# A change to a kernel

A Trainium2 kernel in Tile. Each change is traced through the code before it is run; then its result is given, and at the end why.

## The inputs

From the reference program:

~~~python
D_MODEL = 1024
BATCH = 1
SEQ = 128
DEPTH = 1
DEC_BATCH = 1
DEC_SEQ = 1024
PAST_LEN = 128
GRID_W = 64
D_RNN = 1024
N_LRU_HEADS = 4
LRU_HEAD_DIM = D_RNN // N_LRU_HEADS
LRU_C = 8.0
CONV_W = 4
CONV_LEFT = 2
CONV_RIGHT = 1
D_FNET = 512
N_FNET_GROUPS = 8
FNET_GROUP_DIM = D_FNET // N_FNET_GROUPS
N_IN = 2 * D_RNN + D_FNET + 2 * D_MODEL
D_FF = ((8 * D_MODEL + 3 * 256 - 1) // (3 * 256)) * 256
EPS = 1e-6
kernel_name = "hybrid_rglru_fnet_diffusion_step"
_drawn_inputs = setup_inputs
def setup_inputs(seed: int = 0) -> dict:
    key = jax.random.key(seed)
    ks = jax.random.split(key, 26)
    f32 = jnp.float32
    nrm = lambda k, s, sc: jax.random.normal(k, s, f32) * sc
    u = jax.random.uniform(ks[15], (DEPTH, 2, D_RNN), f32, minval=0.9, maxval=0.999)
    a0 = u ** (1.0 / LRU_C)
    lru_lambda = jnp.log(a0) - jnp.log1p(-a0)
    return {
        "x_prompt": nrm(ks[0], (BATCH, SEQ, D_MODEL), 1.0),
        "x_sample": nrm(ks[1], (DEC_BATCH, DEC_SEQ, D_MODEL), 1.0),
        "state_lru": nrm(ks[2], (DEC_BATCH, DEPTH, 2, D_RNN), 0.5),
        "c": nrm(ks[3], (DEC_BATCH, D_MODEL), 1.0),
        "c_ctx": nrm(ks[4], (D_MODEL,), 1.0),
        "norm1_g": 1.0 + nrm(ks[5], (DEPTH, D_MODEL), 0.02),
        "norm2_g": 1.0 + nrm(ks[6], (DEPTH, D_MODEL), 0.02),
        "ada_w": nrm(ks[7], (DEPTH, D_MODEL, 6 * D_MODEL), 0.02),
        "ada_b": nrm(ks[8], (DEPTH, 6 * D_MODEL), 0.02),
        "w_in": nrm(ks[9], (DEPTH, D_MODEL, N_IN), D_MODEL ** -0.5),
        "b_in": nrm(ks[10], (DEPTH, N_IN), 0.02),
        "conv_w": nrm(ks[11], (DEPTH, CONV_W, D_RNN), CONV_W ** -0.5),
        "conv_b": nrm(ks[12], (DEPTH, D_RNN), 0.02),
        "lru_wa": nrm(ks[13], (DEPTH, 2, N_LRU_HEADS, LRU_HEAD_DIM, LRU_HEAD_DIM), LRU_HEAD_DIM ** -0.5),
        "lru_ba": nrm(ks[14], (DEPTH, 2, D_RNN), 0.02),
        "lru_wx": nrm(ks[16], (DEPTH, 2, N_LRU_HEADS, LRU_HEAD_DIM, LRU_HEAD_DIM), LRU_HEAD_DIM ** -0.5),
        "lru_bx": nrm(ks[17], (DEPTH, 2, D_RNN), 0.02),
        "lru_lambda": lru_lambda,
        "w_lru_out": nrm(ks[18], (DEPTH, D_RNN, D_MODEL), D_RNN ** -0.5),
        "w_fnet_out": nrm(ks[19], (DEPTH, D_FNET, D_MODEL), D_FNET ** -0.5),
        "w_out": nrm(ks[20], (DEPTH, D_MODEL, D_MODEL), D_MODEL ** -0.5),
        "ffn_w_in": nrm(ks[21], (DEPTH, D_MODEL, 2 * D_FF), D_MODEL ** -0.5),
        "ffn_w_out": nrm(ks[22], (DEPTH, D_FF, D_MODEL), D_FF ** -0.5),
        "final_g": 1.0 + nrm(ks[23], (D_MODEL,), 0.02),
    }
def setup_inputs(seed=0):
    import zlib
    import numpy as np
    out = dict(_drawn_inputs(seed))
    spreads = {}
    factors = {'norm1_g': 4.608, 'norm2_g': 7.801, 'lru_ba': 8.0, 'lru_bx': 7.469, 'final_g': 2.907}
    for name, (base, spread) in spreads.items():
        noise = np.random.default_rng([zlib.crc32(name.encode()), seed]).standard_normal(out[name].shape)
        drawn = base * np.exp(spread * noise) if base else spread * noise
        out[name] = __import__('jax').numpy.asarray(drawn.astype(out[name].dtype))
    for name, factor in factors.items():
        out[name] = (out[name] * factor).astype(out[name].dtype)
    return out
~~~

## The kernel

This version passes the check below. Parts that the changes do not touch are left out, as marked.

~~~python
import math
import sys
from contextlib import ExitStack
import numpy as np
import concourse.bass as bass
import concourse.tile as tile
from concourse import mybir
from concourse._compat import with_exitstack
F32 = mybir.dt.float32
F32R = mybir.dt.float32r
AF = mybir.ActivationFunctionType
ALU = mybir.AluOpType
PSUM = bass.MemoryType.PSUM
DRAM = bass.MemoryType.DRAM
P = 128
D = 1024
KD = D // P
LAT = 1024
CTX = 128
T = LAT + CTX
CH = T // 3
H = T // 2
# ... lines 23 to 30 stand in the diff
EPS = 1e-6
NT = 33
MARGIN = 2.0
_VECS = [("n1g", 8), ("n2g", 8), ("fg", 8), ("b_in", 36), ("cw", 32), ("cb", 8), ("ba", 16), ("bx", 16),
         ("lam", 16), ("st", 16), ("ada_b", 48), ("c", 16)]
# ... lines 36 to 40 left out
    return ap.rearrange("p (c n) -> p c n", c=3)
class Step:
    def __init__(self, t, pe, post=None, pieces=(), pre=None, before=None, quiet=False):
        self.t, self.pe, self.post, self.pieces, self.pre, self.before = t, pe, post, list(pieces), pre, before
        self.quiet, self.after = quiet, None
# ... lines 46 to 52 stand in the diff
    lp = ctx.enter_context(tc.tile_pool(name="lp", bufs=4))
    tp = ctx.enter_context(tc.tile_pool(name="tp", bufs=NT))
    sm = ctx.enter_context(tc.tile_pool(name="sm", bufs=2))
    psa = ctx.enter_context(tc.tile_pool(name="psa", bufs=2, space=PSUM))
    dr = ctx.enter_context(tc.tile_pool(name="dr", bufs=1, space=DRAM))
    pools, open_pools = {}, {}
    def open_pool(key, *defs, **kw):
        for g in reversed(open_pools.pop(key, [])):
            g.__exit__(None, None, None)
        gs = [tc.tile_pool(name=n, bufs=b, reuse_waits="tile", **kw) for n, b in defs]
        for (n, _), g in zip(defs, gs):
            pools[n.rstrip("0123456789")] = g.__enter__()
        open_pools[key] = gs
    def close_pools():
        for key in list(open_pools):
            open_pool(key)
    scope = {"w": 0}
    def scope_w(n):
        scope["w"] = n
        open_pool("w", *([("wraw%d" % n, 4), ("who%d" % n, 5)] if n == 1 else [("wraw%d" % n, 3), ("whl%d" % n, 3)]))
# ... lines 73 to 75 left out
    held = []
# ... lines 77 to 79 left out
    def TT(name, dt=F32, shape=(P, T)):
        t = tp.tile(list(shape), dt, name=name, tag="T")
        held.append(t)
        return t
    def LL(name, shape=(P, T)):
        return lp.tile(list(shape), F32, name=name, tag="L")
    def Z(name="z"):
        return pools["psz"].tile([P, 3, 512], F32, name=name, tag="z")
    def G(name="g"):
        return pools["psg"].tile([P, 2, 512], F32, name=name, tag="g")
    def A(name="a"):
        return psa.tile([P, 512], F32, name=name, tag="a")
# ... lines 92 to 94 left out
    sgb_d = dr.tile([KD, P, T], F32, name="sgb_d")
    gbob_d = dr.tile([KD, P, T], F32, name="gbob_d")
# ... lines 97 to 116 left out
    def V(name, i=0, n=1):
# ... lines 118 to 140 left out
    pieces, scopes = [], []
    state = {"dma": 0, "prep": 0}
    raws, hls = {}, {}
    class Item:
        def __init__(self, dma, prep, scope):
            self.dma, self.prep, self.scope = dma, prep, scope
    def raw_tile():
        return pools["wraw"].tile([P, 1024], F32, name="wr", tag="wr")
    def piece_dma(i):
        src = pieces[i]
# ... lines 151 to 156 left out
    cost = {"A": 0.0, "D": 0.0}
    def piece_prep(i):
        if isinstance(pieces[i], Item):
            hls[i] = pieces[i].prep()
            return
        r = raws.pop(i)
        h = pools["whl"].tile([P, 2, 1024], F32R, name="hl", tag="hl")
        nc_a.copy(h[:, 0], r)
        nc_v.tensor_sub(h[:, 1], r, h[:, 0].bitcast(F32))
        hls[i] = h
        cost["A"] += 1.1
        cost["D"] += 1.25
    def advance(dma_to, prep_to):
        end = next((i for i in range(state["prep"], len(pieces)) if scopes[i] != scope["w"]), len(pieces))
        prep_to = min(prep_to, end)
        dma_to = min(dma_to, end)
        while state["prep"] < prep_to:
            if state["dma"] <= state["prep"]:
                piece_dma(state["dma"])
                state["dma"] += 1
            piece_prep(state["prep"])
            state["prep"] += 1
# ... lines 179 to 186 stand in the diff
            for i, (w, xx) in enumerate(passes):
                for c in range(3):
                    nc_t.matmul(ps[:, c, :CH], w, xx[:, c * CH:(c + 1) * CH],
                                start=(k == first and i == 0), stop=(k == last and i == 2))
    def split(src, hi, lo, eng=None):
        (eng or nc_v.tensor_copy)(hi, src)
        nc_v.tensor_sub(lo, src, hi.bitcast(F32))
    def token_tiles(lo, hi):
        out = []
        for a in range(lo, hi, P):
            n = min(P, hi - a)
            out.append((a + n - P, P - n, a, n))
        return out
    def stat_mean(acc, *spans):
        st = A("st")
        for t, (a, _, _, _) in enumerate(q for s in spans for q in token_tiles(*s)):
            nc_t.matmul(st[:, 2 * t:2 * t + 2], acc[:, a:a + P], omean[:], start=True, stop=True)
# ... lines 204 to 212 left out
    def stat_bcast(rr, dst, skip=None):
# ... lines 214 to 226 left out
        nc_v.tensor_tensor(na, nl, lam, op=ALU.min)
# ... lines 228 to 230 left out
        nc_v.tensor_scalar(e2, ey, 2.0, None, op0=ALU.add)
# ... lines 232 to 244 left out
        nc_v.tensor_scalar(pm, nl, 0.0, None, op0=ALU.max)
        nc_v.scalar_tensor_tensor(spp, ser, 2.0, pm, op0=ALU.mult, op1=ALU.add)
        nc_v.tensor_scalar(spn, spp, -8.0, None, op0=ALU.mult)
        nc_v.tensor_scalar(spp, spp, 8.0, None, op0=ALU.mult)
    hhi, hlo = [None] * KD, [None] * KD
    def ada_split(q):
        hl = []
# ... lines 252 to 261 left out
        ps = A("adaps")
# ... lines 263 to 304 left out
    bg = []
    def drain(n=0):
        while len(bg) > n:
            bg.pop(0)[0]()
    def zpost_sigmoid_spill(dst, bi):
        def post(ps, m):
            s = TT("sg")
            nc_a.activation(v3(s[:]), ps[:, :, :CH], AF.Sigmoid, bias=V("b_in", bi + m))
            nc_p.dma_start(dst[m], s[:])
            cost["A"] += 1.3
        return post
    def zstep(piece, post, m, hi=None, lo=None, free=False):
        box = {}
        def pe(hl):
            ps = Z()
            box["ps"] = ps
            mm3(ps, hl[0], lambda k: k, range(KD), hi or hhi, lo or hlo, 0, KD - 1)
            if free:
                (hi or hhi).clear()
                (lo or hlo).clear()
# ... lines 325 to 366 left out
    def xr_post(ps, b):
# ... lines 368 to 370 left out
        bias = V("b_in", b)
# ... lines 372 to 375 left out
        cw = [V("cw", 8 * k + b) for k in range(4)]
# ... lines 377 to 389 left out
    def gate_steps(b):
        box = {}
        steps = []
        hd = b // 2
        for g in range(4):
            def pe(hl, g=g):
                ps = Z()
                box["ps"] = ps
                if g == 0:
                    box["hl"] = hl[0]
                mm3(ps, box["hl"], lambda k, g=g: 2 * g + k - 2 * hd, (2 * hd, 2 * hd + 1), xchi, xclo,
                    2 * hd, 2 * hd + 1)
            def post(g=g):
                t = TT(f"g{b}_{g}")
                d = g // 2
                nc_a.activation(v3(t[:]), box["ps"][:, :, :CH], AF.Sigmoid,
                                bias=V("ba" if g % 2 == 0 else "bx", 8 * d + b))
                box["g", g] = t
                cost["A"] += 1.3
                if g == 3:
                    bg.extend(lru_tasks(b, box))
                    if b % 2 == 1:
                        for q in (b - 1, b):
                            del xchi[q], xclo[q]
            steps.append(Step(2.95, pe, post, [gatew[b // 2, b % 2]] if g == 0 else [], quiet=g < 3))
        return steps
    def lru_tasks(b, box):
# ... lines 417 to 437 left out
        def f_scan(d):
# ... lines 439 to 444 left out
            else:
# ... lines 446 to 449 left out
                nc_v.tensor_tensor_scan(rv(sq[d], LAT, T), rv(a[d], LAT, T), rv(r[d], LAT, T), 0.0,
                                        op0=ALU.mult, op1=ALU.add)
                nc_v.tensor_copy(stt[:, 8 + b:9 + b], sq[d][:, LAT:LAT + 1])
        def f_rec():
            nc_v.tensor_add(sq[0], sq[0], sq[1])
        def f_p():
            nc_v.tensor_mul(sq[0], sq[0], e["gel"])
            nc_p.dma_start(p_d[b], sq[0][:])
            del xc[b]
            for q in (a, sq, r, gi):
                q.clear()
            box.clear()
            e.clear()
        seq = [(f_load, 0, 0)]
        for f, ca, cd in ((f_exp, 1.35, 0), (f_tanh, 1.35, 0), (f_ix, 0, 1.35), (f_sq, 0, 0.7), (f_m2, 0, 1.35),
                          (f_sqrt, 1.3, 0), (f_scan, 0, 3.1)):
            for d in range(2):
                seq.append(((lambda f=f, d=d: f(d)), ca, cd))
        seq.append((f_rec, 0, 1.35))
        seq.append((f_p, 0, 1.35))
        return seq
# ... lines 471 to 489 stand in the diff
                    rh = hl_k[:, 0, (k % 4) * 256:(k % 4) * 256 + 256]
                    rl = hl_k[:, 1, (k % 4) * 256:(k % 4) * 256 + 256]
                    th, tl = hhi[k][:, t * P:(t + 1) * P], hlo[k][:, t * P:(t + 1) * P]
                    nc_t.matmul(ps, th, rh, start=(k == 0), stop=False)
                    nc_t.matmul(ps, th, rl, start=False, stop=False)
                    nc_t.matmul(ps, tl, rh, start=False, stop=(k == KD - 1))
# ... lines 496 to 502 stand in the diff
                nc_v.tensor_add(xs[t // 4][:, t % 4:t % 4 + n, :], z, bias.to_broadcast([P, n, 256]))
            cost["D"] += 3.5
# ... lines 505 to 633 stand in the diff
            t = LL("pl")
            nc_s.dma_start(t[:], p_d[k])
            lbox["p", k] = t
        def g(k):
            if k + 1 < KD:
# ... lines 639 to 646 stand in the diff
        q = lbox.pop(("gbob", m))
        nc_v.tensor_mul(v3(s[:]), ps[:, :, :CH], v3(s[:]))
        nc_v.tensor_add(s, s, q)
        for h in range(2):
            sc = s[:, h * H:(h + 1) * H]
            t = mx[h][m] = TT("mx", F32R, (P, 2, H))
            nc_a.copy(t[:, 0], sc)
            nc_v.tensor_sub(t[:, 1], sc, t[:, 0].bitcast(F32))
        cost["D"] += 4.2
        cost["A"] += 1.4
    x2 = [None] * KD
    acc2 = {}
    def resid(dst, ps, gq, m, src, lo, hi):
        e = min(hi, LAT)
        nc_v.scalar_tensor_tensor(dst[:, lo:e], ps[:, :e - lo], mods[:, gq, 0, m:m + 1], src[:, lo:e],
                                  op0=ALU.mult, op1=ALU.add)
        if e < hi:
            nc_v.scalar_tensor_tensor(dst[:, e:hi], ps[:, e - lo:hi - lo], mods[:, gq, 1, m:m + 1], src[:, e:hi],
                                      op0=ALU.mult, op1=ALU.add)
# ... lines 666 to 669 left out
    def accum_sq(m, lo, hi, add, new=None):
# ... lines 671 to 679 left out
    def mm_half(ps, w, ks, xs, first=True, last=True):
# ... lines 681 to 688 left out
    def wo_step(m, half):
        box = {}
        lo = half * H
        def pe(hl):
            if half == 0:
                w = hl[0]
                if m >= 5:
                    lbox["wo", m] = w
            else:
                w = lbox.pop(("wo", m)) if m >= 5 else hl[0]
            ps = box["ps"] = G()
            mm_half(ps, lambda e, k: w[:, e, k * P:(k + 1) * P], range(KD), lambda k: (mx[half][k][:, 0], mx[half][k][:, 1]))
            if m == (4 if half else KD - 1):
                mx[half][:] = [None] * KD
                if half:
                    scope_w(1)
        def post():
            src = lbox.pop(("x", m, half))
# ... lines 707 to 721 left out
        def pre():
# ... lines 723 to 732 left out
    def norm2_bcast(half):
# ... lines 734 to 739 left out
        dst, skip = [], []
# ... lines 741 to 754 left out
        def f(k):
            norm2_scale(k, 0)
            t = bop[k] = TT("b1", F32R, (P, 2, H))
            o = x2[k][:, :H]
            nc_a.activation(t[:, 0], o, AF.Identity, bias=mods[:, 1, 0, k:k + 1])
            nc_v.scalar_tensor_tensor(t[:, 1], o, mods[:, 1, 0, k:k + 1], t[:, 0].bitcast(F32), op0=ALU.add,
                                      op1=ALU.subtract)
            norm2_shift(k, 0)
        return [((lambda k=k: f(k)), 1.6, 1.6) for k in (1, 5, 2, 6, 3, 7, 0, 4)]
    def norm2_tasks1():
        def f(q):
            for k in (q, q + 4):
                norm2_scale(k, 1)
                norm2_shift(k, 1)
            b12, b2 = x2[q][:, H:], x2[q + 4][:, H:]
            t = b22[q] = TT("b22", F32R, (P, 2, H))
            nc_a.copy(t[:, 0], b2)
            nc_v.tensor_sub(x2[q][:, :H], b12, x2[q][:, :H])
            nc_v.tensor_sub(b12, b2, b12)
            nc_v.tensor_sub(t[:, 1], b2, t[:, 0].bitcast(F32))
        def g(q):
            b2 = x2[q + 4][:, H:]
            nc_v.tensor_sub(b2, b2, x2[q][:, :H])
            nc_v.tensor_sub(x2[q + 4][:, :H], x2[q + 4][:, :H], b2)
            for k in (q, q + 4):
                thi[k] = TT("thi", F32R, (P, 2, H))
                tlo[k] = TT("tlo", F32R, (P, 2, H))
                split(two(x2[k][:]), thi[k], tlo[k][:], nc_a.copy)
                x2[k] = None
# ... lines 784 to 788 left out
        def f(k):
            if name == "B11":
                return bop[k][:, 0], bop[k][:, 1]
            if name == "B21":
                return bop[k + 4][:, 0], bop[k + 4][:, 1]
            if name == "B22":
                return b22[k][:, 0], b22[k][:, 1]
            q, c = {"T1": (k, 0), "T3": (k, 1), "T4": (k + 4, 0), "T2": (k + 4, 1)}[name]
            return thi[q][:, c], tlo[q][:, c]
# ... lines 798 to 803 left out
    def unit_items(j, rest):
# ... lines 805 to 812 left out
        def parts(src):
# ... lines 814 to 843 left out
        tail = [Item(no, lambda: parts(un.x[:, 512:]), 1), Item(no, lambda: parts(un.x[:, 0:512]), 1),
                Item(no, lambda: parts(un.a2[:, 512:]), 1), Item(no, s4_, 1)]
        return s2 + tail if rest else head + s2 + a12 + tail
    def unit_steps(j, rest=None, W=None):
# ... lines 848 to 851 left out
            def pe(hl):
                if first:
                    setattr(un, grp, G())
                w = hl[0]
                mm_half(getattr(un, grp), lambda e, k: w[:, e, k * P:(k + 1) * P], range(4), x_of(x), first)
# ... lines 857 to 868 left out
            nc_v.tensor_add(two(un.w1[:, 0:H]), ps("be"), two(un.w1[:, 0:H]))
# ... lines 870 to 897 left out
        for n, item in zip(order, items):
            grp, x, first, post = todo[n]
# ... lines 900 to 913 left out
    def fo_step(gi, m):
# ... lines 915 to 917 left out
        box = {}
        def pe(hl):
            ps = Z()
            box["ps"] = ps
            if m % per == 0:
                fbox["w"] = hl[0]
            mm3(ps, fbox["w"], lambda j: (m % per) * n + j - js[0], js, shi, slo, js[0], js[-1])
        def post():
            resid2(x2[m], box["ps"], 3, m, x2[m])
            resid(x2[m], box["ps"][:, 2, :], 3, m, x2[m], 768, T)
            cost["D"] += 1.6
            nxt = GRPS[gi + 1]
            if m % 2 == 0 and m // 2 < len(nxt):
                s_load(nxt[m // 2])
            if m % 2 == 1 and m // 2 < len(nxt):
                s_split(nxt[m // 2])
            if m == KD - 1:
                for j in js:
                    del shi[j], slo[j]
        def pre():
# ... lines 938 to 940 left out
        return Step(1.47 * n, pe, post, [w_ff[gi - 1, m // 2] if n == 4 else w_ff2[m // 4]] if m % per == 0 else [],
                    pre=pre)
    SPANS = ((640, T), (0, CH), (CH, 640))
    def last_step(si, ms):
        lo, hi = SPANS[si]
        js = GRPS[-1]
        box = {}
# ... lines 948 to 969 left out
        def post():
            for b, m in enumerate(ms):
                resid(x2[m], box["ps"][:, b, :], 3, m, x2[m], lo, hi)
            for m in ms:
                accum_sq(m, lo, hi, nc_v.tensor_add if (si == 2 and m > 5) or (si == 1 and m > 5) else nc_p.tensor_add, TT)
        return Step(0.0, pe, post, [w_ff[len(GRPS) - 2, q] for q in range(3)] if si == 0 and ms[0] == 0 else [])
    def final_bcast(si):
        lo, hi = SPANS[si]
        a = A("bc")
        nb["bc"] = a
        stat_bcast(nb["rr"], [a[:, t * P:(t + 1) * P] for t in range((hi - lo) // P)])
    def final_out(si, groups=((0,), (1,), (2,), (3,), (4,), (5,), (6,), (7,)), bc=None):
        lo, hi = SPANS[si]
        bc = nb["bc"] if bc is None else bc
        for ks in groups:
            t = TT("yt", shape=(P, len(ks), hi - lo))
            for i, k in enumerate(ks):
                nc_v.scalar_tensor_tensor(t[:, i], x2[k][:, lo:hi], V("fg", k), bc[:, :hi - lo], op0=ALU.mult,
                                          op1=ALU.mult)
            nc_s.dma_start(y_out[ks[0]:ks[-1] + 1, :, lo:hi].rearrange("k p n -> p k n"), t[:])
    steps = []
    for m in range(KD):
        steps.append(zstep(w_in[8 + m], yr_post, m))
    gbp = zpost_sigmoid_spill(sgb_d, 28)
    gap = zpost_sigmoid_spill(sga_d, 20)
# ... lines 995 to 1001 stand in the diff
        steps.append(g())
# ... lines 1003 to 1020 stand in the diff
    wo1[6].cap, wo1[7].cap = 1, 0
    steps += wo1
    wo2 = [wo_step(m, 1) for m in (7, 6, 5, 0, 1, 2, 3, 4)]
    wo2[0].cap, wo2[1].cap = 0, 1
    wo2[1].before = lambda: norm2_sum(0)
    p1 = wo2[1].pe
    wo2[1].pe = lambda hl: (p1(hl), norm2_bcast(0))
    wo2[2].before = lambda: (bg.extend(norm2_tasks0()), drain(7))
    for q, n in ((3, 5), (4, 4), (5, 3), (6, 2), (7, 0)):
        wo2[q].before = lambda n=n: drain(n)
    for q in wo2:
        q.quiet = True
    steps += wo2
    pu = [unit_steps(j, None, (lambda: TT("w1")) if j > 1 else (lambda: LL("w1"))) for j in range(NPRE)]
    order = [(0, 1), (1, 1), (0, 2), (1, 2), (2, 1), (3, 1), (2, 2), (4, 1), (3, 2), (5, 1), (4, 2), (5, 2)]
    pre_items = {}
    for i, (j, n) in enumerate(order):
# ... lines 1038 to 1046 left out
        elif i < 10:
            st.before = lambda n=9 - i: drain(n)
        steps.append(st)
    steps[-1].before = drain
# ... lines 1051 to 1073 left out
    for gi, js in enumerate(GRPS):
        if gi + 1 < len(GRPS):
            for m in range(KD):
                steps.append(fo_step(gi, m))
            if gi == 0:
                steps[-KD].before = lambda: open_pool("z", ("psz2", 2), space=PSUM)
            continue
        for si in range(3):
            ss = [last_step(si, ms) for ms in ((0, 1, 2), (3, 4, 5), (6, 7))]
            if si == 0:
                ss[0].before = acc2.clear
            elif si == 1:
                ss[1].before = lambda: nb.update(rr=stat_sum(acc2["a"], *SPANS[0]))
                q1 = ss[1].pe
                ss[1].pe = lambda hl, p1=q1: (p1(hl), final_bcast(0))
                ss[2].before = lambda: final_out(0)
            else:
                q1 = ss[1].pe
                ss[1].pe = lambda hl, p1=q1: (p1(hl), final_bcast(1))
                ss[2].before = lambda: final_out(1, [(0, 1), (2, 3)])
            steps += ss
    ends = []
    for s in steps:
        pieces.extend(s.pieces)
# ... lines 1098 to 1105 stand in the diff
    x_load(0, 1)
    zz = [None] * 4
    accs = {}
    def square(k):
        if k == 0:
            accs["a"] = LL("acc")
            nc_a.activation(accs["a"], x[0], AF.Square)
        else:
            sq = LL("sq")
            nc_a.activation(sq, x[k], AF.Square)
            (nc_p if k < 6 else nc_v).tensor_add(accs["a"], accs["a"], sq)
    def bias_row(q0):
        ps = A("bw")
        for q in (q0, q0 + 1):
            n = 0
            for k in range(KD):
                for i in range(2):
                    nc_t.matmul(ps[:4, (q - q0) * P:(q - q0 + 1) * P], b4[:, k, :], hls[q][:, i, k * P:(k + 1) * P],
# ... lines 1124 to 1145 left out
    ps = ada_mm(ada_split(1))
# ... lines 1147 to 1189 left out
    for k in range(KD):
# ... lines 1191 to 1195 left out
        if k == 3:
            row = bias_row(2)
            zc.append(TT("zc"))
            nc_v.tensor_mul(v3(zc[2][:]), zz[2][:, :, :CH], v3(bct[:]))
            del hls[2]
# ... lines 1201 to 1204 left out
    zc.append(TT("zc"))
    nc_v.tensor_mul(v3(zc[3][:]), zz[3][:, :, :CH], v3(bct[:]))
    for q in range(2):
        nc_v.tensor_mul(zc[q], zc[q], bct)
    for q in range(4):
# ... lines 1210 to 1215 stand in the diff
    tP = 0.0
    cost["A"] = cost["D"] = 10.0
    for i in range(4, len(steps)):
        s = steps[i]
        if i + 1 < len(steps) and steps[i + 1].pre is not None and not getattr(steps[i + 1], "pd", False):
            steps[i + 1].pd = True
            steps[i + 1].pre()
        prep_to = ends[i] + s.cap
        advance(prep_to + (5 if scope["w"] == 1 else 2), prep_to)
        if s.before is not None:
            s.before()
        hl = [hls[q] for q in range(ends[i] - len(s.pieces), ends[i])]
        s.pe(hl)
        for q in list(hls):
            if q < ends[i]:
                del hls[q]
        del hl
        cost["A"] = max(cost["A"], tP)
        cost["D"] = max(cost["D"], tP)
# ... lines 1235 to 1244 left out
        if s.after is not None:
            s.after()
        steps[i] = None
    nc_p.dma_start(st_out, stt[:])
# ... lines 1249 to 1256 left out
def _dft(n):
    j = np.arange(n)
    th = 2.0 * np.pi * ((j[:, None] * j[None, :]) % n) / n
    return np.cos(th), -np.sin(th)
def _consts():
    c16, s16 = _dft(16)
    c64, s64 = _dft(64)
# ... lines 1264 to 1274 stand in the diff
def _cols(v):
    v = np.asarray(v).reshape(-1, P)
    return v.T
def kernel(**inputs):
    import concourse.bacc as _bacc
# ... lines 1280 to 1282 left out
    g = {k: np.asarray(v) for k, v in inputs.items()}
    xs = np.concatenate([g["x_sample"][0], g["x_prompt"][0]], axis=0)
    xT = xs.T.reshape(KD, P, T)
    c2 = np.stack([g["c"][0], g["c_ctx"]], axis=0)
    vecs = np.concatenate([
# ... lines 1288 to 1290 left out
        c2.reshape(2, KD, P).transpose(2, 1, 0).reshape(P, 16)], axis=1)
    aw = g["ada_w"][0]
    ada1 = aw[:, :2048].reshape(4, 2, P, 2, 4, 256).transpose(4, 0, 2, 1, 3, 5).reshape(4, 4, P, 2, 512)
    ada2 = aw.T.reshape(6, 8, P, D)
    w_in = g["w_in"][0]
    w_xf = w_in[:, 2048:2560].reshape(2, 4, P, 2, 256).transpose(3, 0, 2, 1, 4).reshape(2, 2, P, 1024)
# ... lines 1297 to 1311 stand in the diff
    nc = _bacc.Bacc("TRN2", target_bir_lowering=False, num_devices=1)
    arrays, args = {}, []
    for name, a in arrs.items():
        a = np.ascontiguousarray(a)
        arrays[f"in_{name}_dram"] = a
        args.append(nc.dram_tensor(f"in_{name}_dram", a.shape, _mybir.dt.from_np(a.dtype), kind="ExternalInput").ap())
    for i, shape in enumerate([(KD, P, T), (P, 16)]):
        args.append(nc.dram_tensor(f"out_{i}_dram", shape, F32, kind="ExternalOutput").ap())
# ... lines 1320 to 1322 left out
    yT = r.results[0]["out_0_dram"].reshape(D, T)
    y = np.ascontiguousarray(yT.T)
    st = r.results[0]["out_1_dram"].reshape(P, 2, KD).transpose(1, 2, 0).reshape(1, 1, 2, D)
    return (y[LAT:].reshape(1, CTX, D), y[:LAT].reshape(1, LAT, D), np.ascontiguousarray(st))
~~~

## The check

Each version is built for the chip and then run in the instruction-level simulator with its race detector on. The run must end, and the outputs must be finite and agree with the reference within bounds. A version can fail by a data race, a semaphore race, a deadlock, NaN or inf, wrong values, a read of memory that it has not written, or a refusal by the build. The simulator fills memory that was never written with NaN and refuses most reads of bytes that still belong to an earlier tile. Tile gives a tile its slot at its first write; tiles of one tag take their slots in the order in which the code first writes them, while other ready work may be reordered; a deadlock over slots is found when the kernel is built.

## Change 1, to the kernel above

~~~diff
--- before.py
+++ after.py
@@ -23,8 +23,9 @@
 HC = H // 2
 NPRE = 6
 NW = 33
-ND = 16 * NW
-NF = ND + CTX
+NC = 34
+C2 = 2 * NC
+NF = 8 * NW + NC
 FF = 2816
 NJ = FF // P
 GRPS = [[0, 1]] + [list(range(s, s + 4)) for s in range(2, NJ, 4)]
@@ -46,7 +47,7 @@
         self.cap = 3 - max(1, len(self.pieces))
 @with_exitstack
 def kernel_body(ctx: ExitStack, tc: tile.TileContext, xT, vecs, cbc, bfb, ada1, ada2, w_in, w_xf, gatew,
-                         w_lru, w_fnet, w_out, w_uv, w_ff, w_ff2, dftc, dftx, identd, y_out, st_out):
+                         w_lru, w_fnet, w_fnq, w_out, w_uv, w_ff, w_ff2, dftc, dftx, identd, y_out, st_out):
     nc = tc.nc
     nc_v, nc_a, nc_p, nc_t, nc_s = nc.vector, nc.scalar, nc.gpsimd, nc.tensor, nc.sync
     cst = ctx.enter_context(tc.tile_pool(name="cst", bufs=1))
@@ -179,8 +180,13 @@
         while state["dma"] < dma_to:
             piece_dma(state["dma"])
             state["dma"] += 1
+    woven = []
+    def weave():
+        for f in woven.pop(0) if woven else ():
+            f()
     def mm3(ps, hl, wk, ks, xhi, xlo, first, last):
         for k in ks:
+            weave()
             whi = hl[:, 0, wk(k) * P:(wk(k) + 1) * P]
             wlo = hl[:, 1, wk(k) * P:(wk(k) + 1) * P]
             passes = ((whi, xhi[k]), (whi, xlo[k]), (wlo, xhi[k]))
@@ -471,19 +477,23 @@
     fx = {}
     F = {}
     fhi, flo = [None] * 4, [None] * 4
+    nyq = {}
     def xf_before():
         drain()
-        fx["dc"] = TT("dc", shape=(P, 900))
+        fx["dc"] = TT("dc", shape=(P, 836))
         nc_s.dma_start(fx["dc"][:], dftc)
-        fx["dx"] = TT("dx", shape=(P, 768))
-        nc_s.dma_start(fx["dx"][:, :256], dftx)
-        nc_s.dma_start(fx["dx"][:, 256:], bfb[0:1, :].to_broadcast([P, 512]))
+        fx["dx"] = TT("dx", shape=(P, 968))
+        nc_s.dma_start(fx["dx"][:, :456], dftx)
+        nc_s.dma_start(fx["dx"][:, 456:], bfb[0:1, :].to_broadcast([P, 512]))
+        fx["uc"] = TT("uc", shape=(P, 4, 2 * C2))
+        fx["vb"] = TT("vb", shape=(P, 2, 4, P))
     def xf_step(hf):
         box = {}
         def pe(hl):
             zs = [Z(), Z()]
             box["zs"] = zs
             for t in range(9):
+                weave()
                 ps = zs[t // 6][:, (t % 6) // 2, (t % 2) * 256:(t % 2) * 256 + 256]
                 for k in range(KD):
                     hl_k = hl[k // 4]
@@ -496,7 +506,7 @@
         def post():
             xs = [TT(f"X{hf}{q}", shape=(P, 4, 256)) for q in range(3)]
             fx["X", hf] = xs
-            bias = fx["dx"][:, None, 256 + 256 * hf:512 + 256 * hf]
+            bias = fx["dx"][:, None, 456 + 256 * hf:712 + 256 * hf]
             for t in range(0, 9, 2):
                 n = 2 if t < 8 else 1
                 z = box["zs"][t // 6][:, (t % 6) // 2, :n * 256].rearrange("p (a b) -> p a b", a=n)
@@ -505,129 +515,211 @@
             box.clear()
         return Step(23.5, pe, post, [w_xf[hf, 0], w_xf[hf, 1]], before=xf_before if hf == 0 else None)
     def dft_a(ct):
-        def pe(hl):
+        c0 = (ct % 2) * P
+        def part(q):
             X = fx["X", ct // 2]
-            c0 = (ct % 2) * P
-            u = TT("u", shape=(P, 2, NW, 16))
-            uv = u.rearrange("p c w r -> p c r w")
-            for q in range(4):
-                ps = A()
-                for e in range(2):
-                    i = 2 * q + e
-                    nc_t.matmul(ps[:, e * 4 * NW:(e + 1) * 4 * NW], X[i // 4][:, i % 4, c0:c0 + P],
-                                fx["dc"][:, 0:4 * NW], start=True, stop=True)
-                pv = ps[:, :8 * NW].rearrange("p (e c r w) -> p c e r w", e=2, c=2, r=2)
-                for c in range(2):
-                    o = uv[:, c, 4 * q:4 * q + 4, :].rearrange("p (e r) w -> p e r w", e=2)
-                    (nc_v.tensor_copy if c else nc_a.copy)(o, pv[:, c])
-            fx["U", ct] = u
-            uc = TT("uc", shape=(P, 256))
+            if q == 0:
+                fx["U", ct] = TT("u", shape=(P, 2, NW, 16))
+            uv = fx["U", ct].rearrange("p c w r -> p c r w")
             ps = A()
-            nc_t.matmul(ps[:, :256], X[2][:, 0, c0:c0 + P], fx["dx"][:, 0:256], start=True, stop=True)
-            nc_v.tensor_copy(uc, ps[:, :256])
-            fx["Uc", ct] = uc
+            for e in range(2):
+                i = 2 * q + e
+                nc_t.matmul(ps[:, e * 4 * NW:(e + 1) * 4 * NW], X[i // 4][:, i % 4, c0:c0 + P],
+                            fx["dc"][:, 0:4 * NW], start=True, stop=True)
+            pv = ps[:, :8 * NW].rearrange("p (e c r w) -> p c e r w", e=2, c=2, r=2)
+            for c in range(2):
+                o = uv[:, c, 4 * q:4 * q + 4, :].rearrange("p (e r) w -> p e r w", e=2)
+                (nc_v.tensor_copy if c else nc_a.copy)(o, pv[:, c])
+            cost["A"] += 0.5
+            cost["D"] += 0.5
+        def ctx_part():
+            X = fx["X", ct // 2]
+            ps = A()
+            nc_t.matmul(ps[:, :2 * C2], X[2][:, 0, c0:c0 + P], fx["dx"][:, 0:2 * C2], start=True, stop=True)
+            nc_v.tensor_copy(fx["uc"][:, ct, :], ps[:, :2 * C2])
             if ct % 2 == 1:
                 del fx["X", ct // 2]
-            cost["A"] += 2.0
-            cost["D"] += 2.4
-        return Step(2.6, pe)
+            cost["D"] += 0.4
+        return [lambda q=q: part(q) for q in range(4)] + [ctx_part]
     def dft_b(ct):
-        def pe(hl):
-            u = fx.pop(("U", ct)).rearrange("p c w r -> p c (w r)")
-            va = TT("va", shape=(P, 4, 256))
-            vb = TT("vb", shape=(P, 256))
+        def part(q):
+            pair, o = ct // 2, ct % 2
+            u = fx["U", ct].rearrange("p c w r -> p c (w r)")
             dc = fx["dc"]
-            for q in range(3):
-                ps = A()
-                n = 2 if q < 2 else 1
-                m = P if q < 2 else 16
-                for e in range(n):
-                    j = 2 * q + e
-                    o = ps[:m, e * 256:(e + 1) * 256]
-                    nc_t.matmul(o, u[:, 0, P * j:P * j + m], dc[:, 132:388], start=True, stop=False)
-                    nc_t.matmul(o, u[:, 1, P * j:P * j + m], dc[:, 388:644], start=False, stop=True)
-                if q < 2:
-                    (nc_a.copy if q else nc_v.tensor_copy)(va[:, 2 * q:2 * q + 2, :],
-                                                           ps[:].rearrange("p (e n) -> p e n", e=2))
-                else:
-                    nc_v.tensor_copy(vb[:m, :], ps[:m, :256])
-            fx["V", ct] = (va, vb)
-            cost["A"] += 0.7
-            cost["D"] += 1.1
-        return Step(4.3, pe)
-    def dft_c(ct):
-        def pe(hl):
-            va, vb = fx.pop(("V", ct))
-            uc = fx.pop(("Uc", ct))
-            f = TT(f"F{ct}", shape=(P, NF))
-            F[ct] = f
+            if o == 0 and q < 2:
+                fx["va", pair, q] = TT("va", shape=(P, 2, 4, P))
+            n = 2 if q < 2 else 1
+            m = P if q < 2 else 16
+            dst = fx["va", pair, q] if q < 2 else fx["vb"][:, pair:pair + 1]
+            ps = A()
+            pv = ps.rearrange("p (e i n) -> p e i n", e=2, i=2)
+            for e in range(n):
+                j = 2 * q + e
+                for i in range(2):
+                    nc_t.matmul(pv[:m, e, i, :], u[:, i, P * j:P * j + m], dc[:, 132 + i * P:132 + (i + 1) * P],
+                                start=True, stop=True)
+            nc_a.copy(dst[:m, :, 0:2, o * 64:o * 64 + 64], pv[:m, :n, :, 0:64])
+            nc_v.tensor_copy(dst[:m, :, 2:4, o * 62:o * 62 + 62], pv[:m, :n, :, 64:126])
+            for i in range(2):
+                nc_v.tensor_copy(dst[:m, :, 3 - i, 124 + 2 * o:126 + 2 * o], pv[:m, :n, i, 126:128])
+            if q == 2:
+                del fx["U", ct]
+            cost["A"] += 0.5
+            cost["D"] += 0.9
+        return [lambda q=q: part(q) for q in range(3)]
+    def dft_c(pair, odd):
+        def grid_part():
+            f = F[pair, odd] = LL("F", (P, 2, NF))
             dc = fx["dc"]
-            fr = f[:, :ND].rearrange("p (r w) -> p r w", w=NW)
+            re, im = (3, 2) if odd else (0, 1)
             ps = A()
             for e in range(4):
+                va = fx["va", pair, e // 2]
                 o = ps[:, e * P:(e + 1) * P]
-                nc_t.matmul(o, va[:, e, 0:P], dc[:, 644:772], start=True, stop=False)
-                nc_t.matmul(o, va[:, e, P:256], dc[:, 772:900], start=False, stop=True)
-            nc_a.copy(fr[:, :, 0:32].rearrange("p r (j w) -> p j r w", j=4),
-                      ps[:].rearrange("p (j r w) -> p j r w", j=4, w=8))
+                nc_t.matmul(o, va[:, e % 2, re, :], dc[:, 580:708], start=True, stop=False)
+                nc_t.matmul(o, va[:, e % 2, im, :], dc[:, 708:836], start=False, stop=True)
+            pv = ps[:].rearrange("p (j h r w) -> p h j r w", j=4, h=2, w=8)
+            for h in range(2):
+                (nc_v.tensor_copy if h else nc_a.copy)(
+                    f[:, h, :8 * NW].rearrange("p (r w) -> p r w", w=NW)[:, :, 0:32].rearrange(
+                        "p r (j w) -> p j r w", j=4), pv[:, h])
+            cost["A"] += 0.5
+            cost["D"] += 0.5
+        def rest_part():
+            f = F.pop((pair, odd))
+            dc, dx, vb, uc = fx["dc"], fx["dx"], fx["vb"], fx["uc"]
+            re, im = (3, 2) if odd else (0, 1)
             ps = A()
             o = ps[:, :16]
-            nc_t.matmul(o, vb[:16, 0:P], dc[:16, 644:772:8], start=True, stop=False)
-            nc_t.matmul(o, vb[:16, P:256], dc[:16, 772:900:8], start=False, stop=True)
-            o = ps[:, 64:192]
-            nc_t.matmul(o, dc[:, 132:260], uc[:, 0:P], start=True, stop=False)
-            nc_t.matmul(o, dc[:, 388:516], uc[:, P:256], start=False, stop=True)
-            nc_v.tensor_copy(fr[:, :, 32:33], ps[:, :16].rearrange("p (r w) -> p r w", w=1))
-            nc_v.tensor_copy(f[:, ND:NF], ps[:, 64:192])
-            cost["A"] += 0.7
-            cost["D"] += 0.7
-        return Step(2.6, pe)
-    def f_split():
-        fx.clear()
-        for ct in range(4):
-            fhi[ct] = TT(f"fhi{ct}", F32R, (P, NF))
-            flo[ct] = TT(f"flo{ct}", F32R, (P, NF))
-            split(F.pop(ct), fhi[ct], flo[ct], nc_a.copy)
-        cost["A"] += 4.4
-        cost["D"] += 5.2
+            nc_t.matmul(o, vb[:16, pair, re, :], dc[:16, 580:708:8], start=True, stop=False)
+            nc_t.matmul(o, vb[:16, pair, im, :], dc[:16, 708:836:8], start=False, stop=True)
+            o = ps[:, 64:64 + C2]
+            if odd:
+                seq = [(dx[:, 136 + 62 * (1 - t):264 + 62 * (1 - t)], uc[:, 2 * pair + t, C2:]) for t in range(2)]
+                seq += [(dx[:, 326 + 2 * (1 - t):454 + 2 * (1 - t)], uc[:, 2 * pair + t, :C2]) for t in range(2)]
+            else:
+                seq = [(dc[:, 388 + 64 * (1 - t):516 + 64 * (1 - t)], uc[:, 2 * pair + t, :C2]) for t in range(2)]
+            for i, (w, xx) in enumerate(seq):
+                nc_t.matmul(o, w, xx, start=(i == 0), stop=(i == len(seq) - 1))
+            for h in range(2):
+                nc_v.tensor_copy(f[:, h, :8 * NW].rearrange("p (r w) -> p r w", w=NW)[:, :, 32:33],
+                                 ps[:, 8 * h:8 * h + 8].rearrange("p (r w) -> p r w", w=1))
+            nc_v.tensor_copy(f[:, :, 8 * NW:], ps[:, 64:64 + C2].rearrange("p (h n) -> p h n", h=2))
+            if odd:
+                for r in (0, 32, 64):
+                    nc_s.dma_start(nyq["f"][r + 4 * pair:r + 4 * pair + 4], f[124:128])
+            i = 2 * pair + odd
+            fhi[i] = TT(f"fhi{i}", F32R, (P, 2, NF))
+            flo[i] = TT(f"flo{i}", F32R, (P, 2, NF))
+            split(f, fhi[i], flo[i], nc_a.copy)
+            if odd:
+                for q in range(2):
+                    del fx["va", pair, q]
+                if pair == 1:
+                    fx.clear()
+                    x_, r = nyq["x"], nyq.pop("f")
+                    nc_a.copy(x_[:72], r[:72])
+                    nc_v.tensor_sub(x_[32:40], r[32:40], x_[32:40].bitcast(F32))
+            cost["A"] += 1.0
+            cost["D"] += 1.5
+        return [grid_part, rest_part]
+    def nyq_before():
+        nyq["x"] = TT("nqx", F32R, (P, 2, NF))
+        nyq["f"] = TT("nqf", F32, (P, 2, NF))
+        nc_p.memset(nyq["f"][:72], 0.0)
+        r = LL("nqr", (P, 1024))
+        nc_p.memset(r[:72], 0.0)
+        for o in (0, 32, 64):
+            nc_s.dma_start(r[o:o + 8], w_fnq)
+        w = nyq["w"] = TT("nqw", F32R, (P, 1024))
+        nc_a.copy(w[:72], r[:72])
+        nc_v.tensor_sub(w[64:72], r[64:72], w[64:72].bitcast(F32))
+        cost["A"] += 1.1
+        cost["D"] += 1.2
     lbox = {}
-    def load_l(key, src):
-        t = LL("ld")
+    def load_l(key, src, new=None):
+        t = (new or LL)("ld")
         nc_s.dma_start(t[:], src)
         lbox[key] = t
-    def ob_step(m):
+    ob_op = {}
+    def ob_item(m):
         box = {}
-        def pe(hl):
-            ps = Z()
-            box["ps"] = ps
-            for k in range(4):
-                w = [[hl[0][:, e, (4 * r + k) * P:(4 * r + k + 1) * P] for e in range(2)] for r in range(2)]
-                parts = [(0, 0, lambda f: f[:, 0:10 * NW], 10 * NW), (0, 1, lambda f: f[:, 10 * NW:], NF - 10 * NW),
-                         (1, 2, lambda f: f[:, :ND].rearrange("p (r w) -> p r w", w=NW)[:, :, 1:NW], 512)]
-                for r, c, cols, n in parts:
-                    for i, (we, x_) in enumerate(((0, fhi), (0, flo), (1, fhi))):
-                        nc_t.matmul(ps[:, c, :n], w[r][we], cols(x_[k]),
-                                    start=(k == 0 and i == 0), stop=(k == 3 and i == 2))
-        def post():
-            g = TT("gbob")
-            s = lbox.pop(("sgb", m))
+        def dma():
+            box["r"] = raw_tile()
+            nc_s.dma_start(box["r"][:], w_fnet[m])
+        def prep():
+            if m % 2 == 0:
+                ob_op[m // 2] = pools["whl"].tile([P, 2, 1024], F32R, name="hl", tag="hl")
+            h, r = ob_op[m // 2], box.pop("r")
+            s = LL("fe", (P, 512))
+            nc_v.tensor_add(s[:, 0:256], r[:, 0:256], r[:, 256:512])
+            nc_v.tensor_sub(s[:, 256:512], r[:, 512:768], r[:, 768:1024])
+            o = slice((m % 2) * 512, (m % 2) * 512 + 512)
+            nc_a.copy(h[:, 0, o], s)
+            nc_v.tensor_sub(h[:, 1, o], s, h[:, 0, o].bitcast(F32))
+            cost["A"] += 0.6
+            cost["D"] += 1.6
+            return h
+        return Item(dma, prep, 0)
+    def ob_steps(m):
+        box = {}
+        def part(odd, hl):
+            w = ob_op[m // 2]
             ps = box["ps"]
-            grid = lambda t: t[:, :LAT].rearrange("p (r w) -> p r w", w=64)
-            g3, s3 = grid(g), grid(s)
-            nc_v.tensor_mul(g3[:, 0:10, 0:NW], ps[:, 0, :10 * NW].rearrange("p (r w) -> p r w", w=NW),
-                            s3[:, 0:10, 0:NW])
-            nc_v.tensor_mul(g3[:, 10:16, 0:NW], ps[:, 1, :6 * NW].rearrange("p (r w) -> p r w", w=NW),
-                            s3[:, 10:16, 0:NW])
-            nc_v.tensor_mul(g[:, LAT:], ps[:, 1, 6 * NW:6 * NW + CTX], s[:, LAT:])
-            pv = ps[:, 2, :].rearrange("p (r w) -> p r w", w=32)[:, :, :31]
-            nc_v.tensor_mul(g3[:, 15:0:-1, 63:32:-1], pv[:, 1:16, :], s3[:, 15:0:-1, 63:32:-1])
-            nc_v.tensor_mul(g3[:, 0:1, 63:32:-1], pv[:, 0:1, :], s3[:, 0:1, 63:32:-1])
-            nc_p.dma_start(gbob_d[m], g[:])
-            cost["D"] += 2.2
+            for k in range(2):
+                for i, (we, x_) in enumerate(((0, fhi), (0, flo), (1, fhi))):
+                    o = (m % 2) * 512 + odd * 256 + k * P
+                    for c in range(2):
+                        nc_t.matmul(ps[:, c, :NF], w[:, we, o:o + P], x_[2 * k + odd][:, c, :],
+                                    start=(not odd and k == 0 and i == 0), stop=(odd == 1 and k == 1 and i == 2),
+                                    skip_group_check=odd == 1)
+        def pe_e(hl):
+            box["ps"] = G()
+            part(0, hl)
+            for c in range(2):
+                nc_t.matmul(box["ps"][:, c, :NF], nyq["w"][:72, m * P:(m + 1) * P], nyq["x"][:72, c, :], start=False,
+                            stop=True)
+        def post_e():
+            box["e"] = TT("eb", shape=(P, 2, NF))
+            nc_a.copy(box["e"], box["ps"][:, :2, :NF])
+            cost["A"] += 0.8
+        def pe_o(hl):
+            part(1, hl)
+            if m % 2 == 1:
+                del ob_op[m // 2]
             if m == KD - 1:
                 fhi.clear()
                 flo.clear()
-        return Step(5.9, pe, post, [w_fnet[m]], pre=lambda: load_l(("sgb", m), sgb_d[m]))
+                nyq.clear()
+        def post_o():
+            g = TT("gbob")
+            s = lbox.pop(("sgb", m))
+            ps, eb = box["ps"], box["e"]
+            half = lambda t: t[:, :LAT].rearrange("p (h r w) -> p h r w", h=2, w=64)
+            rows = lambda t: t[:, :2, :8 * NW].rearrange("p h (r w) -> p h r w", w=NW)
+            ctx_ = lambda t: t[:, :2, 8 * NW:NF]
+            n = LAT + C2
+            d = TT("df", shape=(P, 16 * NW + C2))
+            nc_v.scalar_tensor_tensor(d[:, :16 * NW].rearrange("p (h n) -> p h n", h=2), eb[:, :, :8 * NW], 2.0,
+                                      ps[:, :2, :8 * NW], op0=ALU.mult, op1=ALU.subtract)
+            nc_v.scalar_tensor_tensor(d[:, 16 * NW:].rearrange("p (h n) -> p h n", h=2), ctx_(eb), 2.0, ctx_(ps),
+                                      op0=ALU.mult, op1=ALU.subtract)
+            for h in range(2):
+                nc_v.tensor_mul(half(g)[:, h, :, 0:NW], rows(ps)[:, h], half(s)[:, h, :, 0:NW])
+            nc_v.tensor_mul(g[:, LAT:n].rearrange("p (h n) -> p h n", h=2), ctx_(ps),
+                            s[:, LAT:n].rearrange("p (h n) -> p h n", h=2))
+            dv = d[:, :16 * NW].rearrange("p (r w) -> p r w", w=NW)[:, :, 1:32]
+            grid = lambda t: t[:, :LAT].rearrange("p (r w) -> p r w", w=64)
+            g3, s3 = grid(g), grid(s)
+            nc_v.tensor_mul(g3[:, 15:0:-1, 63:32:-1], dv[:, 1:16, :], s3[:, 15:0:-1, 63:32:-1])
+            nc_v.tensor_mul(g3[:, 0:1, 63:32:-1], dv[:, 0:1, :], s3[:, 0:1, 63:32:-1])
+            k = CTX - C2
+            nc_v.tensor_mul(g[:, n:][:, ::-1], d[:, 16 * NW + 1:16 * NW + 1 + k], s[:, n:][:, ::-1])
+            nc_p.dma_start(gbob_d[m], g[:])
+            cost["D"] += 3.2
+            box.clear()
+        return (Step(1.95, pe_e, post_e, [ob_item(m), ob_item(m + 1)] if m % 2 == 0 else []),
+                Step(1.65, pe_o, post_o, pre=lambda: load_l(("sgb", m), sgb_d[m], TT)))
     phi, plo = [None] * KD, [None] * KD
     def p_tasks():
         def f(k):
@@ -639,8 +731,8 @@
                 f(k + 1)
             phi[k] = TT(f"phi{k}", F32R)
             plo[k] = TT(f"plo{k}", F32R)
-            split(lbox.pop(("p", k)), phi[k], plo[k])
-        return [((lambda: f(0)), 0, 0)] + [((lambda k=k: g(k)), 0, 2.1) for k in range(KD)]
+            split(lbox.pop(("p", k)), phi[k], plo[k], nc_a.copy)
+        return [((lambda: f(0)), 0, 0)] + [((lambda k=k: g(k)), 1.2, 1.4) for k in range(KD)]
     mx = [[None] * KD, [None] * KD]
     def oa_post(ps, m):
         s = lbox.pop(("sga", m))
@@ -995,7 +1087,7 @@
     gs = [zstep(w_in[28 + m], gbp, m) for m in range(KD)] + [zstep(w_in[20 + m], gap, m, free=m == KD - 1) for m in range(KD)]
     def g():
         return gs.pop(0)
-    steps += [g() for _ in range(4)]
+    steps += [g() for _ in range(3)]
     for hd in range(4):
         steps.append(zstep(w_in[2 * hd], xr_post, 2 * hd))
         steps.append(zstep(w_in[2 * hd + 1], xr_post, 2 * hd + 1))
@@ -1003,18 +1095,38 @@
         steps.extend(gate_steps(2 * hd))
         steps.append(g())
         steps.extend(gate_steps(2 * hd + 1))
-    steps += [xf_step(0), g(), dft_a(0), xf_step(1), dft_b(0), dft_a(1), g(), dft_c(0), dft_b(1), dft_a(2), g(), dft_c(1), dft_b(2), dft_a(3), dft_c(2), dft_b(3), dft_c(3)]
-    gs[0].before = f_split
-    steps += gs
-    ob = [ob_step(m) for m in range(KD)]
-    ob[0].before = lambda: bg.extend(p_tasks())
-    steps += ob
+    xf0, xf1 = xf_step(0), xf_step(1)
+    da = [dft_a(ct) for ct in range(4)]
+    db = [dft_b(ct) for ct in range(4)]
+    dc = [[dft_c(pair, odd) for odd in range(2)] for pair in range(2)]
+    one = lambda fs: [[f] for f in fs]
+    steps += [xf0, g(), xf1]
+    xf1.before = lambda: woven.extend(one(da[0] + da[1][:4]))
+    tail = gs[:]
+    gs.clear()
+    tail[0].before = lambda: woven.extend([[da[1][4], db[0][0]]] + one(db[0][1:] + db[1] + da[2][:2]))
+    tail[1].before = lambda: (nyq_before(), woven.extend(one(da[2][2:4]) + [[da[2][4], da[3][0]]] + one(da[3][1:4])
+                                                         + [[da[3][4], dc[0][0][0]], [dc[0][0][1]]]))
+    tail[2].before = lambda: woven.extend(one(dc[0][1] + db[2] + db[3]))
+    tail[3].before = lambda: woven.extend(one(dc[1][0] + dc[1][1]))
+    steps += tail
+    ob = [ob_steps(m) for m in range(KD)]
+    ob[0][0].before = lambda: (open_pool("z", ("psg0", 3), space=PSUM), drain())
+    pt = [f for f, _, _ in p_tasks()]
+    ob[0][0].after = pt[0]
+    for m in range(KD):
+        ob[m][0].cap = 2
+        ob[m][1].after = pt[m + 1]
+    steps.append(ob[0][0])
+    for m in range(1, KD):
+        steps += [ob[m][0], ob[m - 1][1]]
+    steps.append(ob[-1][1])
     oa = []
     for m in range(KD):
         s = zstep(w_lru[m], oa_post, m, phi, plo, m == KD - 1)
         s.pre = lambda m=m: (load_l(("sga", m), sga_d[m]), load_l(("gbob", m), gbob_d[m]))
         oa.append(s)
-    oa[0].before = drain
+    oa[0].before = lambda: (drain(), open_pool("z", ("psz1", 2), space=PSUM))
     steps += oa
     wo1 = [wo_step(m, 0) for m in range(KD)]
     wo1[0].before = lambda: open_pool("z", ("psg1", 3), space=PSUM)
@@ -1098,8 +1210,8 @@
         ends.append(len(pieces))
     past = False
     for q in pieces:
-        past = past or isinstance(q, Item)
-        scopes.append(1 if isinstance(q, Item) else 2 if past else 0)
+        past = past or isinstance(q, Item) and q.scope == 1
+        scopes.append(q.scope if isinstance(q, Item) else 2 if past else 0)
     advance(2, 0)
     nc_v.tensor_add(sel, ident[:4, 0:2], ident[:4, 2:4])
     ada_load(1)
@@ -1210,6 +1322,7 @@
         block_out(q, zc[q])
     zc.clear()
     zz.clear()
+    accs.clear()
     del hls[3], bct, rr, st, row
     bg.append((softplus, 0, 5.0))
     bg.extend(ada_tasks())
@@ -1264,11 +1377,13 @@
     c128, s128 = _dft(128)
     i2 = np.eye(2)
     a = [np.kron(i2, c64[:, :NW]), np.kron(i2, s64[:, :NW])]
-    cc, sc = np.kron(i2, c64), np.kron(i2, s64)
+    even, odd, nyq = np.kron(i2, c64[:, :32]), np.kron(i2, s64[:, 1:32]), np.kron(i2, c64[:, 32:33])
+    z = lambda n: np.zeros((P, n))
     cw, sw = [np.einsum("wv,rs->wrsv", np.eye(8), m).reshape(P, P) / 256.0 for m in (c16, -s16)]
-    dftc = np.concatenate(a + [cc, sc, -sc, cc, cw, sw], axis=1).astype(np.float32)
-    dftx = (np.concatenate([c128, s128], axis=1) / math.sqrt(128 * 64)).astype(np.float32)
-    return dftc, dftx, np.eye(P, dtype=np.float32)
+    dftc = np.concatenate(a + [even, odd, nyq, even, -odd, nyq, z(64), even, z(64), cw, sw], axis=1)
+    r = math.sqrt(128 * 64)
+    dftx = np.concatenate([c128[:, :C2] / r, s128[:, :C2] / r, z(62), -odd, z(66), z(126), nyq, z(2)], axis=1)
+    return dftc.astype(np.float32), dftx.astype(np.float32), np.eye(P, dtype=np.float32)
 def _blocks(w):
     k, n = w.shape
     return w.reshape(k // P, P, n // P, P).transpose(2, 1, 0, 3).reshape(n // P, P, k)
@@ -1297,15 +1412,21 @@
     w4 = np.stack([g["lru_wa"][0, 0], g["lru_wx"][0, 0], g["lru_wa"][0, 1], g["lru_wx"][0, 1]])
     gatew = w4.reshape(4, 4, 2, P, 2, P).transpose(1, 4, 3, 0, 2, 5).reshape(4, 2, P, 1024)
     wn = g["w_fnet_out"][0]
-    mirror = np.array([64 * q + (-r) % 64 for q in range(8) for r in range(64)])
-    w_fnet = np.concatenate([_blocks(wn), _blocks(wn[mirror])], axis=2)
+    rows = lambda f, q, n: np.concatenate([f(64 * g) for g in range(4 * q, 4 * q + 4)] + [np.zeros((n, D), wn.dtype)])
+    zero = np.zeros((1, D), wn.dtype)
+    parts = [[rows(lambda o: wn[o:o + 32], q, 0) for q in range(2)],
+             [rows(lambda o: np.concatenate([zero, wn[o + 63:o + 32:-1]]), q, 0) for q in range(2)],
+             [rows(lambda o: wn[o + 1:o + 32], q, 4) for q in range(2)],
+             [rows(lambda o: wn[o + 63:o + 32:-1], q, 4) for q in range(2)]]
+    w_fnet = np.concatenate([_blocks(np.concatenate(p)) for p in parts], axis=2)
+    w_fnq = wn[32::64]
     wf = g["ffn_w_out"][0]
     w_ff = wf[256:].reshape(5, 4, P, 4, 2, P).transpose(0, 3, 2, 4, 1, 5).reshape(5, 4, P, 1024)
     w_ff2 = wf[:256].reshape(2, P, 2, 4, P).transpose(2, 1, 3, 0, 4).reshape(2, P, 1024)
     dftc, dftx, ident = _consts()
     arrs = {
         "xT": xT, "vecs": vecs, "cbc": c2, "bfb": g["b_in"][0][2048:2560].reshape(1, 512), "ada1": ada1, "ada2": ada2,
-        "w_in": _blocks(w_in), "w_xf": w_xf, "gatew": gatew, "w_lru": _blocks(g["w_lru_out"][0]), "w_fnet": w_fnet,
+        "w_in": _blocks(w_in), "w_xf": w_xf, "gatew": gatew, "w_lru": _blocks(g["w_lru_out"][0]), "w_fnet": w_fnet, "w_fnq": w_fnq,
         "w_out": _blocks(g["w_out"][0]), "w_uv": _blocks(g["ffn_w_in"][0]), "w_ff": w_ff, "w_ff2": w_ff2,
         "dftc": dftc, "dftx": dftx, "ident": ident,
     }
~~~

### Trace

1. Hunks in order.
 - Constants: NC=34, C2=68, NF=8*33+34=298; ND goes.
 - Signature: adds `w_fnq`.
 - `mm3`, `xf_step`: call `weave()` per k or t.
 - `xf_before`: `dc` 836 wide, `dx` 968, new T tiles `uc`, `vb`.
 - `dft_a/b/c`: become part lists on psa banks; V is kept as even/odd parts in `va`, `vb`; F moves to tag L; `f_split` goes.
 - `nyq_before`: tiles `nqx`, `nqf`, `nqw` (T) and `nqr` (L).
 - `ob_item`, `ob_steps`: folded weights in shared `hl` tiles; G PSUM tiles in two phases.
 - `p_tasks`: the split's hi copy moves to ScalarE.
 - Schedule: `tail`, `psg0`, `psz1`.
 - Scopes: only scope-1 Items set `past`. `accs.clear()` is added.
 - Host: new `dftc`, `dftx`, `w_fnet`, `w_fnq`.

2. Table offsets. `dftc` is 132 | even 64, odd 62, nyq 2 to 260 | even, -odd, nyq to 388 | z64 to 452 | even to 516 | z64 to 580 | cw to 708 | sw to 836. The code reads 132+i*128, 388+64*(1-t), 580:708 and 708:836, all matching. `dftx` is 68+68=136, z62 to 198, -odd to 260, z66 to 326, z126 to 452, nyq to 454, z2 to 456. At t=0, 198:326 puts -odd in outputs 0..61; at t=1, 136:264 puts it in 62..123. The nyq slices 328:456 and 326:454 land in 124,125 and 126,127. The bias moves to 456, agreeing with `456 + 256 * hf`.

3. Are the parts algebraically right? With S=-sin, V=(U0+iU1)(C+iS). The even part has re=U0C (index 0), im=U1C (1). The odd part has re=-U1S, from the i=1 block with -odd (index 3), and im=U0S (2); `re, im = (3, 2) if odd else (0, 1)` agrees. Nyquist goes to `3 - i`: U0 to re, U1 to im. Columns 0:62, 62:124, 124:126, 126:128 fill indices 2 and 3; 0:64 and 64:128 fill 0 and 1. `vb` is written and read in rows :16 only. Nothing in `va` is left as NaN.

4. F coverage. `grid_part` writes w 0..31 of each of 8 rows in both h, `rest_part` writes w=32, then 34 context columns per h: 264+34=298. The bank holding `ps[:, :16]` and `ps[:, 64:132]` has two groups, the first finished before the second's start. The Trainium skill's PSUM page says a first matmul clears written bits over the bank, not data, so the first result survives.

5. Weave counts against calls. xf1 calls 9 times: 5+4=9. Each tail zstep calls 8 times. tail[0]: 1+2+3+2=8. tail[1]: 2+1+3+1+1=8. tail[2]: 2+3+3=8. tail[3]: 4. U0,U1 precede db0,db1; X0 is deleted in da[1][4], after its last reader; dc[0][0] follows db1; dc[1] follows db3. g() usage is 3+8+1=12 of 16 if the two printed appends in the hd loop are the only ones, leaving four tails, the last with `free=True`.

6. Does tag T run out (33 slots)? At tail[3]: hhi/hlo 16, dc/dx/uc/vb 4, pair-1 va 2, nqx/nqf/nqw 3, fhi/flo 0 and 1: 29. fhi2/flo2 make 31, fhi3/flo3 make 33. The only other holder visible is tail[2]'s sigmoid, freed when its store lands, which depends on no later tile. The next tile, tail[3]'s sigmoid, waits for releases of the `fx` or hhi tiles, neither depending on it. Tight, but no cycle. tail[1] reaches 16+4+3+2+2+3=30 plus a sigmoid. Tag L holds one F, one `nqr` or a short `fe` together.

7. Tag hl, 3 buffers. Items 2m',2m'+1 share one tile, deleted in `pe_o` of odd m. At e2, items 4,5 are prepared while tiles 0,1 live: three. At e4: tiles 1,2,3. At e6, ends=8 with cap 2 also prepares two w_lru pieces: tile 2 (until o5), tile 3, w_lru0, w_lru1 make four. Is that a deadlock? The w_lru1 copy waits for o5's matmuls. Those need ob tile 2, fhi/flo and the ScalarE copy of `eb` for m=5, all before or independent of w_lru1. e6's matmuls need tile 3, already prepared, and a third G buffer. The raw slot for piece 11 comes from w_lru0's preparation, whose hl slot was freed at o3. The copy merely comes later. A stall, not a cycle.

8. PSUM space: psa 2 banks; psg0 3*2=6; total 8. Z is 2*3=6 and the pools are swapped under key "z". At e_m the live G tiles are m, m-1 and perhaps m-2 in its post: three.

9. Accumulation in `ob_steps`. Each c has its own bank; `start` is true only for even, k=0, i=0. The Nyquist matmuls have `start=False, stop=True`. `post_e` reads e; then the odd part adds with start False. No other tile shares those banks, so the bits stay set and ps becomes e+o. The skill allows a synchronised read of a partial sum mid-group; the read and the later writes touch one tile, so Tile orders them. Then d=2e-ps=e-o, the value at negated (r,w), which is what the mirrored columns need. `skip_group_check` is a builder keyword whose definition is not visible; it is no ground for a fault.

10. Nyquist rows. `x_[:72]` is hi everywhere, 32:40 becomes lo; w has 64:72 as lo. Products are hi*hi, hi*lo, lo*hi. Rows 8..31 and 40..63 are zero from both memsets over :72. Row order 4*pair+2*o+g matches `wn[32::64]`. `nyq_before` runs in tail[1], before the first `nyq["f"]` transfer in tail[2]. Starts 32 and 64 match in both subtraction inputs, so the VectorE quadrant hazard does not arise.

11. Weights. Even rows: wn[o..o+31] plus (0, wn[63..33]); odd rows: 31 entries minus the mirror, then 4 zero rows, so F rows 124..127 add nothing there. `_blocks` gives 256 columns per part, four make 1024; `fe` takes 0:256+256:512 and 512:768-768:1024; the offset `(m%2)*512+odd*256+k*128` matches, as does `x_[2*k+odd]`.

12. Output mirror. `d[:, 529:589]` is frequencies 1..60 into `g[:, 1092:]` reversed: column 127 gets 1, column 68 gets 60. Grid columns 33..63 use w 31..1; row 0 is handled separately. All 1152 columns of g are written before its store. Each VectorE operation has at most one PSUM input.

13. `p_tasks` gives 9 entries: pt[0] after e0, pt[m+1] after o_m, so phi[7] exists before oa[0]. The sgb preload for o_m runs one step earlier. Arguments and `arrs` agree in order (w_fnet, w_fnq, w_out). Scope-0 Items keep `past` false, so the w_lru pieces stay in scope 0.

14. Weighing: no fault remains. The riskiest accesses are the odd accumulation after `post_e`'s read, closed by the same-tile dependency and `start=False`, and the slot limits, where T reaches exactly 33 and hl waits for o5. Unseen lines could hold another T tile. The forecast is a pass, a slot deadlock being the main alternative.

Verdict before the run: it passes the check (chance of passing: 80 in 100).

### Result

The version passed the check.

## Why change 1 passed

A near version deadlocked:

~~~text
DeadlockException: Deadlock detected!
Tile pl_5679 (needed by I-5680, InstDMACopy from kernel.py::727) is waiting for a slot of tag 'L' of pool 'lp' (bufs=4); all of that tag's slots are held by ld_5643, ld_5645, ld_5670, ld_5672.
If the tiles on a line above must be live at the same time, raise bufs= for their tag or give some of them another tag.
  line 1438, in kernel: with _tile.TileContext(nc) as tc:
~~~

From that version to this one:

~~~diff
--- before.py
+++ after.py
@@ -1112,7 +1112,10 @@
     steps += tail
     ob = [ob_steps(m) for m in range(KD)]
-    ob[0][0].before = lambda: (open_pool("z", ("psg0", 3), space=PSUM), bg.extend(p_tasks()))
+    ob[0][0].before = lambda: (open_pool("z", ("psg0", 3), space=PSUM), drain())
+    pt = [f for f, _, _ in p_tasks()]
+    ob[0][0].after = pt[0]
     for m in range(KD):
         ob[m][0].cap = 2
+        ob[m][1].after = pt[m + 1]
     steps.append(ob[0][0])
     for m in range(1, KD):
~~~

The place that could most easily break is tag L (`bufs=4`) where the `ob` steps meet the `oa` steps. Each `oa` step's `pre` loads two L tiles (`sga`, `gbob`), and the loop calls the next step's `pre` before the current step's `before`. At `oa[0]`, the loads for `oa[0]` and `oa[1]` already fill all four slots when its `before` calls `drain()`.

The near version queued `bg.extend(p_tasks())`, so that `bg` could still hold an untaken `pl` load when `oa[0]` calls `drain()`. The message shows this: `pl_5679` waits while four `ld` tiles hold tag L. These are the two pairs of `sga` and `gbob`: no other printed load in the `ob` and `oa` steps takes tag L under the name `ld`, since the `sgb` load passes `TT`. They are freed only after `oa_post`, which waits for its step's matmuls; those read `phi` and `plo` for every k, and these come from the waiting `pl`. That closes the cycle.

Here `ob[m][1].after = pt[m + 1]` pins `g(m)` to step o_m. `g(6)` loads the last `pl`; `g(7)`, after o7, only splits it. During o7 tag L holds `pl7` and one `ld` pair: three slots. No printed line refills `bg` between the `drain()` at `ob[0][0]` and `oa[0]`, so the later `drain()` asks for no `pl`.

The rule, four slots and a tile waiting while all are held, comes from the code and the message. The deadlock is found while building, so nothing reaches a chip.

The trace in hindsight. The forecast was right. Step 13 came nearest: `g(7)` follows o7, "so phi[7] exists before oa[0]". It did not count tag L there.

Step 6 is false: "Tag L holds one F, one `nqr` or a short `fe` together". `pl` and the `sga` and `gbob` loads also use L. `g(k)` loads `pl` k+1 before splitting k, so two `pl` are live at once; o7 has three L tiles, and `oa[0]` four `ld`. Step 14's slot limits (T and hl) therefore miss the tag that deadlocked.

The pass settles the doubts on T at 33, hl waiting for o5, and `skip_group_check`. Step 5's condition ("if the two printed appends") was not needed, since every line of the `hd` loop is printed; step 9 rested partly on an unseen keyword.

To carry over. When background tasks that load into a small shared tag are drained at a step, count the slots already taken by the next step's early `pre` loads, and check that freeing them does not need the tasks being drained.
